# Transformer block: gated convolution, sliding-window grouped attention, squared-ReLU MLP, RMS norms

A Trainium2 kernel in raw Bass, and a series of changes to it. Each change is traced through the code, then its result is given.

Weight strips arrive by DMA in `raw`. The scalar engine copies each chunk to a high part in `wgt`, the vector engine subtracts to get the low part, and the tensor engine multiplies the parts as three matmuls. Most strips produce two 128-row halves in `bank[0]` and `bank[1]`; `half_ready` announces each half, and the engine named in `FREES` drains it and raises `free_act` or `free_dve` for that half. `transposed_strip` waits for the count that `frees` gives for the previous strip before it overwrites a bank. Attention runs in blocks of 128 queries and quads of four heads, in PSUM banks 2 to 7 and with further semaphores. All ordering between engines is by explicit semaphores, and many of the thresholds inside `Fori` loops are computed by `at` as linear functions of the loop register.

## The inputs

The reference program's inputs, by name, type and shape:

~~~text
x: float32 [1, 512, 1024]
attn_norm_g: float32 [1, 1024]
w_in: float32 [1, 1024, 6400]
conv_w: float32 [1, 3, 1024]
w_conv_out: float32 [1, 1024, 1024]
attn_sinks: float32 [1, 16]
rel_bias: float32 [32, 16]
w_attn_out: float32 [1, 1024, 1024]
w_o: float32 [1, 1024, 1024]
mlp_norm_g: float32 [1, 1024]
w_up: float32 [1, 1024, 4096]
w_down: float32 [1, 4096, 1024]
final_norm_g: float32 [1024]
~~~

## The kernel

This version passes the check below. Parts that the changes do not touch are left out, as marked.

~~~python
from contextlib import ExitStack
import numpy as np
import concourse.bass as bass
from concourse import mybir
F32 = mybir.dt.float32
F32R = mybir.dt.float32r
ALU = mybir.AluOpType
ACT = mybir.ActivationFunctionType
P = 128
D = 1024
T = 512
KT = D // P
TB = T // P
HEADS, KV, HD = 16, 2, 64
QUADS = 4
WINDOW, BUCKETS, MAX_DIST = 128, 32, 128
FF = 4 * D
EPS, NEG = 1e-6, -1e30
SCALE = HD ** -0.5
COL_B, COL_C, COL_X, COL_Q = 0, D, 2 * D, 3 * D
COL_KV = 4 * D
COL_GC = COL_KV + 2 * KV * HD
COL_GA = COL_GC + D
SC = 256
S_KV, S_Q = 0, 1
S_MIX = S_Q + 4
S_OUT = S_MIX + 3 * 4
S_WO = S_OUT + 4 * 4
S_MLP = S_WO + 4
STRIPS = S_MLP + 8 * 4
def t5_bucket(dist):
    n = np.maximum(dist, 0)
    exact = BUCKETS // 2
    ratio = np.log(np.maximum(n, exact).astype(np.float32) / exact) / np.log(MAX_DIST / exact)
    large = np.minimum(exact + (ratio * (BUCKETS - exact)).astype(np.int32), BUCKETS - 1)
    return np.where(n < exact, n, large)
def weight_slot(s):
    if s < S_MIX:
        return 0 if s == S_KV else (1, 2)[(s - S_Q) % 2]
    if s < S_OUT:
        return (1, 0, 2)[(s - S_MIX) % 3]
    return (1, 0, 2, 0)[(s - S_OUT) % 4]
def raw_slot(c):
    if c < 2 * S_Q:
        return 2 + c
    if c < 2 * S_MIX:
        return (c - 2 * S_Q) % 4
    if c < 2 * S_OUT:
        return (c - 2 * S_MIX) % 3
    return (0, 1, 3, 2)[(c - 2 * S_OUT) % 4]
def raw_uses(c):
    return sum(raw_slot(x) == raw_slot(c) for x in range(c + 1))
def raw_back(c):
    return next((d for d in range(1, c + 1) if raw_slot(c - d) == raw_slot(c)), None)
KINDS = (["kv"] + ["q"] * 4 + ["c", "x", "b"] * 4 + ["gc", "co", "ga", "ao"] * 4 + ["up"] * 16)
FREES = {"kv": "AD", "q": "AD", "c": "AA", "x": "DD", "b": "DD", "gc": "AA", "co": "DD", "ga": "AA",
         "ao": "DD", "up": "AA"}
def row_matrix(s):
    if S_WO <= s < S_MLP:
        return 0
    return (s - S_MLP) // 8 + 1 if s >= S_MLP and (s - S_MLP) % 8 >= 4 else None
def transposed_before(s):
    return sum(row_matrix(x) is None for x in range(s))
def frees(engine, half, t):
    return sum(FREES[KINDS[x]][half] == engine for x in range(t + 1))
class Pass:
    def __init__(self, reg, first, end):
        self.reg, self.first, self.end = reg, first, end
def at(f, x, step, it):
    if isinstance(it, int):
        return f(x + step * it)
    v = [f(x + step * i) for i in range(it.first, it.end)]
    slope = v[1] - v[0]
    assert all(b - a == slope for a, b in zip(v, v[1:]))
    return it.reg * slope + (v[0] - slope * it.first)
def keys_of(n):
    return ((1,), P) if isinstance(n, int) and n == 0 else ((0, 1), 0)
def index(it):
    return it if isinstance(it, int) else it.reg
def first_of(it):
    return it if isinstance(it, int) else it.first
def build(nc, x, attn_norm_g, w_in, conv_w, w_conv_out, attn_sinks, rel_bias, w_attn_out, w_o,
          mlp_norm_g, w_up, w_down, final_norm_g, out):
    ctx = ExitStack()
    with ctx:
        base = -(-nc.sbuf_base // 64) * 64
        top = [base]
        def place(name, shape, dt=F32, offset=None):
            size = 4 * int(np.prod(shape[1:]))
            if offset is None:
                offset = top[0]
                top[0] = -(-(offset + size) // 64) * 64
            return nc.alloc_sbuf_tensor_at(name, shape, dt, offset=offset)
# ... lines 94 to 142 left out
        bias_rows = nc.dram_tensor("bias_rows", (HEADS, 3 * P), F32)
        bank = [ctx.enter_context(nc.psum_tensor(f"bank{i}", [P, T], F32)) for i in range(8)]
        B_SC, B_PT, B_PV, B_VT = 2, 4, 6, 7
        def sem(name):
            return ctx.enter_context(nc.semaphore(name))
# ... lines 148 to 177 left out
        def wait(eng, s, value):
            if not isinstance(value, int) or value > 0:
                eng.wait_ge(s, value)
        def wait_apart(eng, s, value):
            wait(eng, s, value)
            if not isinstance(value, int):
                eng.sem_inc(passed, 1)
        def f32(ap):
            return ap.bitcast(F32)
        def cols(start, size):
            return bass.ds(start, size)
        block = ctx.enter_context(nc.Block())
        @block.sync
        def _(sp):
            def load_chunk(c, step, it, src):
                its = [it] if isinstance(it, int) else range(it.first, it.end)
                backs = [raw_back(c + step * i) for i in its]
                n = raw_slot(c + step * first_of(it))
                assert all(raw_slot(c + step * i) == n for i in its)
                if backs[0] is not None:
                    wait_apart(sp, lo_ready, at(lambda v: v - min(backs) + 1, c, step, it))
                dst = raw[n][:, :].rearrange("p (k n) -> p k n", k=src.shape[1])
                sp.dma_start(dst, src).then_inc(raw_in[n], 16)
            def load_t(s, step, it, w, col):
                v = w.rearrange("(k p) n -> p k n", p=P)
                for a in range(2):
                    load_chunk(2 * s + a, 2 * step, it, v[:, 4 * a:4 * a + 4, cols(col, SC)])
            def load_row(s, step, it, w, row_tile, col):
                v = w.rearrange("(k p) n -> p k n", p=P)
                for a in range(2):
                    load_chunk(2 * s + a, 2 * step, it, v[:, cols(row_tile + 2 * a, 2), col:col + 512])
# ... lines 209 to 239 left out
            for b in range(TB):
                for ch in range(2):
                    sp.wait_ge((out_left, out_right)[ch], b + 1)
                    sp.dma_start(out[b * P:(b + 1) * P, 512 * ch:512 * ch + 512],
                                 res[:, b, 512 * ch:512 * ch + 512]).then_inc(out_done, 16)
            sp.wait_ge(out_done, 16 * 2 * TB)
        @block.gpsimd
        def _(pool):
            g = nc.gpsimd
            g.memset(ident[:, :], 0.0).then_inc(ident_step, 1)
            g.memset(eps[:, :], EPS).then_inc(ident_step, 1)
            pool.wait_ge(ident_step, 2)
            g.affine_select(out=ident[:, :], in_=ident[:, :], compare_op=ALU.not_equal, fill=1.0, base=0,
# ... lines 253 to 266 left out
        N_ZEROED = 3
        @block.tensor
        def _(pe):
            mm = nc.tensor.matmul
            def transposed_strip(s, step, it, t, tstep, rhs, hooks={}, k_wait=None,
                                 bank_wait=None, by_chunk=False, swapped=False):
                first = first_of(it)
                w = wgt[weight_slot(s + step * first)][:, :, :].rearrange("p c (k n) -> p c k n", k=KT)
                quarters = [(j, e) for j in range(2) for e in range(2)]
                if by_chunk:
                    quarters = [(j, e) for e, j in quarters]
                for q, (j, e) in enumerate(quarters):
                    if e == 0 and t + tstep * first > 0:
                        who = FREES[KINDS[t - 1 + tstep * first]][j]
                        wait(pe, (free_act if who == "A" else free_dve)[j],
                             at(lambda v: frees(who, j, v), t - 1, tstep, it))
                    if e == 0 and bank_wait:
                        bank_wait(j)
                    if j == 0:
                        wait(pe, lo_ready, at(lambda v: 2 * v + e + 1, s, step, it))
                    for k in range(4 * e, 4 * e + 4):
                        if j == 0 and k_wait:
                            k_wait(k)
                        half = cols((1 - j if swapped else j) * P, P)
                        wh, wl = w[:, 0, k, half], w[:, 1, k, half]
                        mm(bank[j][:, :], wh, rhs[:, 0, k, :], start=(k == 0), stop=False)
                        mm(bank[j][:, :], wh, rhs[:, 1, k, :], start=False, stop=False)
                        last = mm(bank[j][:, :], wl, rhs[:, 0, k, :], start=False, stop=(k == KT - 1))
                    if e == 1:
                        last.then_inc(half_ready[j], 1)
                    for f in hooks.get(q, ()):
                        f()
            def row_strip(s, step, it, m, ch, kh, lhs, k_wait=None, hooks={}):
                w = wgt[weight_slot(s + step * first_of(it))][:, :, :].rearrange("p c (k n) -> p c k n", k=4)
                for b in range(TB):
# ... lines 302 to 304 left out
                    for kk in range(4):
                        k = 4 * kh + kk
                        if b == 0 and kk % 2 == 0:
                            wait(pe, lo_ready, at(lambda v: 2 * v + kk // 2 + 1, s, step, it))
                        if b == 0 and k_wait:
                            k_wait(k)
                        lh = lhs[:, 0, k, b * P:(b + 1) * P]
                        ll = lhs[:, 1, k, b * P:(b + 1) * P]
# ... lines 313 to 315 left out
                        if k == KT - 1:
                            last.then_inc(row_ready, 1)
                        elif kk == 3 and b == TB - 1:
                            last.then_inc(row_part, 1)
                    for f in hooks.get(b, ()):
                        f()
            def scores(n, qd):
                if qd == 0:
                    pe.wait_ge(free_dve[1], 1)
                    wait(pe, qs_ready, 2 * n + 2)
                wait(pe, logits, 4 * n + qd)
                kbs, lo = keys_of(n)
                keys = cols((n + kbs[0] - 1) * P, len(kbs) * P)
                for i in range(4):
                    head = 4 * qd + i
                    acc = bank[B_SC + i // 2][:, 256 * (i % 2) + lo:256 * (i % 2) + 256]
                    q = qs[:, head // 2, head % 2, :]
                    kg = head // (HEADS // KV)
                    mm(acc, q, khi[:, kg, keys], start=True, stop=False)
                    last = mm(acc, q, klo[:, kg, keys], start=False, stop=True)
                last.then_inc(qk_ready, 1)
            def transpose_probs(n, qd):
                wait(pe, p_ready, 4 * n + (qd + 1))
                wait(pe, pt_ready, 8 * n + 2 * qd)
                kbs, _ = keys_of(n)
                for kb in kbs:
                    for i in range(4):
                        c = 2 * (i % 2) + i // 2
                        last = nc.tensor.transpose(bank[B_PT + kb][:, c * P:(c + 1) * P],
                                                   pr[:, qd % 2, i, kb * P:(kb + 1) * P], ident[:, :])
                    last.then_inc(t_ready, 2 // len(kbs))
            def values(n, qd):
                wait(pe, pt_ready, 8 * n + (2 * qd + 2))
                if qd == 0:
                    wait(pe, vs_ready, n + 1)
                wait(pe, pv_out, 4 * n + qd)
                kg = qd // 2
                steps = [(kb, part) for kb in keys_of(n)[0] for part in range(2)]
                for e, (kb, part) in enumerate(steps):
                    last = mm(bank[B_PV][:, :], vs[:, kb, kg, :, :].rearrange("p a d -> p (a d)"), pt[:, part, kb, :],
                              start=(e == 0), stop=(e == len(steps) - 1))
                last.then_inc(pv_ready, 1)
            def x_transpose(b, k):
                return nc.tensor.transpose(bank[k][:, b * P:(b + 1) * P], xn[:, b, k * P:(k + 1) * P], ident[:, :])
            pe.wait_ge(ident_step, 3)
            for b in range(TB):
                pe.wait_ge(xn_ready, b + 1)
                for k in range(KT - 1):
                    x_transpose(b, k)
                if b == 0:
                    pe.wait_ge(rows_in, 16 * 3)
                    nc.tensor.transpose(bank[KT - 1][:, 0:5 * KT], prow[:, :],
                                        ident[0:5 * KT, 0:5 * KT]).then_inc(par_t, 1)
                    continue
                if b == 1:
                    pe.wait_ge(par_ready, 1)
                    x_transpose(0, KT - 1).then_inc(xt_ready, 1)
                x_transpose(b, KT - 1).then_inc(xt_ready, 1)
            def first_tile(k):
                pe.wait_ge(h_ready, k + 1)
            transposed_strip(S_KV, 0, 0, 0, 0, h, k_wait=first_tile, by_chunk=True, swapped=True)
            def value_transposes():
                pe.wait_ge(free_act[0], 1)
                for b in range(TB):
                    last = nc.tensor.transpose(bank[B_VT][:, b * P:(b + 1) * P], ty[:, 1, b * P:(b + 1) * P],
                                               ident[:, :])
                last.then_inc(vt_done, 1)
            with pe.Fori(0, 2) as i:
                it = Pass(i, 0, 2)
                transposed_strip(S_Q, 2, it, 1, 2, h)
                transposed_strip(S_Q + 1, 2, it, 2, 2, h)
            value_transposes()
            def mixer_block(n, it, before):
                def on(f, m, qd):
                    return lambda: f(m, qd)
                prev = before is not None
                transposed_strip(S_MIX, 3, it, 5, 3, h, hooks={
                    1: [on(values, before, 2)] if prev else [],
# ... lines 394 to 406 left out
            def branch_group(it, hooks={}):
                transposed_strip(S_OUT, 4, it, 17, 4, h, hooks=hooks)
                transposed_strip(S_OUT + 1, 4, it, 18, 4, ysplit,
                                 k_wait=lambda k: pe.wait_ge(sp_ready, k // 4 + 1) if k % 4 == 0 else None)
                transposed_strip(S_OUT + 2, 4, it, 19, 4, h)
                transposed_strip(S_OUT + 3, 4, it, 20, 4, asplit,
                                 k_wait=lambda k: pe.wait_ge(sp_ready, k // 4 + 3) if k % 4 == 0 else None)
            branch_group(0, {1: [lambda: values(3, 2), lambda: transpose_probs(3, 3)], 3: [lambda: values(3, 3)]})
            with pe.Fori(1, 4) as j:
                branch_group(Pass(j, 1, 4))
            def residual_transposes(b, ch):
                pe.wait_ge(row_free, 4 * ch + b + 1)
                if ch == 0 and b == 0:
                    pe.wait_ge(row_free, TB)
                if ch == 1 and b == 0:
                    pe.wait_ge(h2_ready, 4)
                for f in range(4):
                    last = nc.tensor.transpose(bank[4 + f][:, b * P:(b + 1) * P],
                                               res[:, b, 512 * ch + f * P:512 * ch + (f + 1) * P], ident[:, :])
                last.then_inc(rt_ready, 1)
            def rt(b, ch):
                return lambda: residual_transposes(b, ch)
            row_strip(S_WO, 0, 0, 0, 0, 0, mix, k_wait=lambda k: pe.wait_ge(mix_ready, k + 1))
            row_strip(S_WO + 1, 0, 0, 0, 0, 1, mix, k_wait=lambda k: pe.wait_ge(mix_ready, k + 1))
            row_strip(S_WO + 2, 0, 0, 0, 1, 0, mix, hooks={1: [rt(0, 0), rt(1, 0)], 2: [rt(2, 0), rt(3, 0)]})
            row_strip(S_WO + 3, 0, 0, 0, 1, 1, mix, hooks={1: [rt(0, 1)], 2: [rt(1, 1)], 3: [rt(2, 1)]})
            def mlp_quarter(it, hooks={}):
                for u in range(4):
                    transposed_strip(S_MLP + u, 8, it, 33 + u, 4, h, hooks=hooks if u == 0 else {},
                                     by_chunk=isinstance(it, int) and u == 0,
                                     k_wait=lambda k: pe.wait_ge(h2_ready, k + 1) if u == 0 else None,
                                     bank_wait=lambda j: pe.wait_ge(row_free, index(it) * 8 + (5 + j))
                                     if u == 0 else None)
                for u in range(4):
                    row_strip(S_MLP + 4 + u, 8, it, index(it) + 1, u // 2, u % 2, hid,
                              k_wait=lambda k: pe.wait_ge(hid_ready, index(it) * 8 + (k + 1)) if u < 2 else None)
            mlp_quarter(0, {0: [rt(3, 1)]})
            with pe.Fori(1, 4) as i:
                mlp_quarter(Pass(i, 1, 4))
        @block.scalar
        def _(act):
            a = nc.scalar.activation
            def slot_free(s, step, it):
                s1 = s + step * first_of(it)
                if s1 < 0:
                    return
                m = row_matrix(s1)
                if m is None:
                    wait(act, half_ready[1], at(lambda v: transposed_before(v) + 1, s, step, it))
                elif (s1 - S_WO) % 2 == 0:
                    wait(act, row_part, at(lambda v: 2 * row_matrix(v) + (v - S_WO) % 4 // 2 + 1, s, step, it))
                else:
                    wait(act, row_ready, at(lambda v: 8 * row_matrix(v) + 4 * ((v - S_WO) % 4 // 2) + 4, s, step, it))
            def hi_chunks(s, step=0, it=0, chunks=(0, 1)):
                s1 = s + step * first_of(it)
                for e in chunks:
                    c, c1 = 2 * s + e, 2 * s1 + e
                    wait(act, raw_in[raw_slot(c1)], at(lambda v: 16 * raw_uses(v), c, 2 * step, it))
                    if e == 0:
                        slot_free(s - 2, step, it)
                    a(wgt[weight_slot(s1)][:, 0, 1024 * e:1024 * e + 1024], raw[raw_slot(c1)][:, :],
                      ACT.Copy).then_inc(hi_ready, 1)
            act.dma_start(prow[0:KT, :], attn_norm_g.rearrange("a (k p) -> (a k) p", p=P)).then_inc(rows_in, 16)
            act.dma_start(prow[KT:2 * KT, :], mlp_norm_g.rearrange("a (k p) -> (a k) p", p=P)).then_inc(rows_in, 16)
            act.dma_start(prow[2 * KT:5 * KT, :], conv_w.rearrange("a t (k p) -> (a t k) p", p=P)).then_inc(rows_in, 16)
            scratch = tz[:, :, :].rearrange("p a n -> p (a n)")[:, 0:D]
            act.wait_ge(ident_step, 2)
            a(rms[:, 0, 0:1], eps[:, :], ACT.Sqrt)
            for b in range(TB):
                act.wait_ge(x_in[b], 16)
                a(ta[:, :, :].rearrange("p a n -> p (a n)"), xn[:, b, :], ACT.Square,
                  accum_out=ssq[:, b:b + 1]).then_inc(sq_done, 1)
                act.wait_ge(sq_done, b + 1)
                a(rms[:, 0, b:b + 1], ssq[:, b:b + 1], ACT.Sqrt, bias=eps[:, :], scale=1.0 / D).then_inc(root_done, 1)
            hi_chunks(S_KV, chunks=(0,))
            act.wait_ge(par_ready, 1)
            act.wait_ge(xt_ready, TB)
            for k in range(KT):
                if k == KT // 2:
                    hi_chunks(S_KV, chunks=(1,))
                a(h[:, 0, k, :], bank[k][:, :], ACT.Copy, scale=pcol[:, g1 + k:g1 + k + 1]).then_inc(h_hi, 1)
            hi_chunks(S_Q)
            act.wait_ge(half_ready[0], 1)
            a(ty[:, 1, :], bank[0][:, :], ACT.Copy).then_inc(free_act[0], 1)
            act.wait_ge(half_ready[1], 1)
            for kg in range(KV):
                for up in range(2):
                    a(khi[HD * up:HD * up + HD, kg, :], bank[1][HD * kg:HD * kg + HD, :], ACT.Copy,
                      scale=SCALE).then_inc(k_hi, 1)
            with act.Fori(0, 2) as i:
                for e in range(2):
                    hi_chunks(S_Q + 1 + e, 2, Pass(i, 0, 2))
                    act.wait_ge(half_ready[0], i * 2 + (2 + e))
                    a(qa[:, cols(i * 4 + 2 * e, 1), :], bank[0][:, :].rearrange("p (a n) -> p a n", a=1),
                      ACT.Copy).then_inc(free_act[0], 1)
            def stage_queries(n):
                wait(act, qk_ready, 4 * n)
                act.wait_ge(free_dve[1], frees("D", 1, S_MIX - 1))
                act.wait_ge(free_act[0], frees("A", 0, S_MIX - 1))
                for par in range(2):
                    half = slice(HD * par, HD * par + HD)
                    a(qs[half, :, par, ::-1], qa[half, :, cols(n * P, P)], ACT.Copy).then_inc(qs_hi, 1)
            def stage_values(n):
                if isinstance(n, int):
                    act.wait_ge(v_ready, 1)
                wait(act, pv_ready, 4 * n)
                kbs, _ = keys_of(n)
                blocks = cols(n + kbs[0] - 1, len(kbs))
                a(vs[:, kbs[0]:2, :, 0, :], vnat[:, blocks, :].rearrange("p b (g d) -> p b g d", g=KV),
                  ACT.Copy).then_inc(vs_hi, 1)
            def exponentials(n, qd):
                wait(act, shift_ready, 4 * n + (qd + 1))
                _, lo = keys_of(n)
                for i in range(4):
                    v = pr[:, qd % 2, i, lo:2 * P]
                    a(v, v, ACT.Exp, bias=neg_m[:, qd % 2, i:i + 1], accum_out=den[:, qd % 2, i:i + 1])
                a(snk_d[:, qd % 2, :], snk_d[:, qd % 2, :], ACT.Exp).then_inc(exp_ready, 1)
            def probs_hi(n, qd):
                wait(act, pv_ready, 4 * n + qd)
                kbs, _ = keys_of(n)
                for kb in kbs:
                    wait(act, t_ready, 8 * n + (2 * qd + kb + 1))
                    a(pt[:, 0, kb, :], bank[B_PT + kb][:, :], ACT.Copy).then_inc(pt_hi, 2 // len(kbs))
            def lo_share(n, qd):
                wait(act, pv_ready, 4 * n + (qd + 1))
                a(pv_low[:, :], bank[B_PV][HD:2 * HD, :], ACT.Copy).then_inc(low_out, 1)
            def mixer_block(n, it, before):
                if before is not None:
# ... lines 535 to 539 left out
                for j in range(2):
                    act.wait_ge(half_ready[j], at(lambda v: v + 1, 5, 3, it))
                    a(ta[:, j, :], bank[j][:, :], ACT.Copy).then_inc(free_act[j], 1)
                    if j == 0 and before is not None:
                        probs_hi(before, 3)
# ... lines 545 to 560 left out
            def split(dst, src, e):
                a(dst[:, 0, 4 * e:4 * e + 4, :], src[:, 4 * e:4 * e + 4, :], ACT.Copy).then_inc(sp_hi, 1)
            def gate(j, t, it):
                used = at(lambda v: frees("D", j, v - 1), t, 4, it)
                act.wait_ge(half_ready[j], at(lambda v: v + 1, t, 4, it))
                act.wait_ge(free_dve[j], used)
                a(ta[:, j, :], bank[j][:, :], ACT.Sigmoid).then_inc(free_act[j], 1)
            def branch_group(it, first):
                if first:
                    probs_hi(3, 2)
                hi_chunks(S_OUT + 1, 4, it)
                if first:
                    act.wait_ge(free_dve[1], frees("D", 1, 16))
                    act.wait_ge(vs_ready, TB)
                    act.wait_ge(logits, QUADS * TB)
# ... lines 576 to 593 left out
                for j in range(2):
                    act.wait_ge(mix_f, index(it) * 2 + (j + 1))
                    a(mix[:, 0, cols(index(it) * 2 + j, 1), :], ty[:, j:j + 1, :], ACT.Copy).then_inc(mix_hi, 1)
            branch_group(0, True)
            with act.Fori(1, 4) as j:
                branch_group(Pass(j, 1, 4), False)
            a(rms3[:, 1, 0:1], eps[:, :], ACT.Sqrt)
            def norm_hi(ch):
                act.wait_ge(rt_ready, TB * (ch + 1))
                for f in range(4):
                    k = 4 * ch + f
                    a(h[:, 0, k, :], bank[4 + f][:, :], ACT.Copy, scale=pcol[:, g2 + k:g2 + k + 1]).then_inc(h2_hi, 1)
            hi_chunks(S_WO + 1)
            act.wait_ge(half_ready[1], transposed_before(S_WO))
            act.dma_start(res[:, :, :], x.rearrange("(b p) n -> p b n", p=P)).then_inc(res_in, 16)
            act.dma_start(gfin[:, :], bass.AP(final_norm_g.tensor, 0, [[0, P], [1, D]])).then_inc(res_in, 16)
            hi_chunks(S_WO + 2)
# ... lines 611 to 614 left out
            def mlp_quarter(it, first=False, last=False):
                for u in range(4):
                    hi_chunks(S_MLP + u + 1, 8, it)
                    for j in range(2):
                        act.wait_ge(half_ready[j], at(lambda v: v + 1, 33 + u, 4, it))
                        a(ta[:, j, :], bank[j][:, :], ACT.Relu).then_inc(free_act[j], 1)
                        act.wait_ge(sqr, index(it) * 8 + (2 * u + j + 1))
                        a(hid[:, 0, 2 * u + j, :], ty[:, j, :], ACT.Copy).then_inc(hid_hi, 1)
                    if first and u == 0:
                        for b in range(TB):
                            act.wait_ge(ss2_ready, b) if b else None
                            a(scratch, res[:, b, :], ACT.Square, accum_out=ss2[:, b:b + 1]).then_inc(ss2_ready, 1)
                for u in range(4):
                    if not (last and u == 3):
                        hi_chunks(S_MLP + u + 5, 8, it)
                    if last and u == 1:
                        for b in range(TB):
                            act.wait_ge(row_free, 8 * 4 + b + 1)
                            if b:
                                act.wait_ge(ss3_ready, b)
                            a(scratch[:, 0:512], res[:, b, 0:512], ACT.Square,
                              accum_out=ss3[:, 0, b:b + 1]).then_inc(ss3_ready, 1)
                        act.wait_ge(ss3_ready, TB)
                        a(rms3[:, 0, :], ss3[:, 0, :], ACT.Identity, bias=eps[:, :],
                          scale=1.0 / D).then_inc(root3_part, 1)
                    if last and u == 3:
                        act.wait_ge(root3_part, 1)
                        for b in range(TB):
                            act.wait_ge(row_free, 8 * 4 + 4 + b + 1)
                            act.wait_ge(ss3_ready, TB + b)
                            a(scratch[:, 0:512], res[:, b, 512:D], ACT.Square,
                              accum_out=ss3[:, 1, b:b + 1]).then_inc(ss3_ready, 1)
                            act.wait_ge(ss3_ready, TB + b + 1)
                            a(rms3[:, 1, b:b + 1], ss3[:, 1, b:b + 1], ACT.Sqrt, bias=rms3[:, 0, b:b + 1],
                              scale=1.0 / D).then_inc(root3_done, 1)
                            act.wait_ge(gained, b + 1)
                            act.wait_ge(fin_step, b + 1)
                            a(res[:, b, 0:512], res[:, b, 0:512], ACT.Copy,
                              scale=rms3[:, 2, b:b + 1]).then_inc(out_left, 1)
            mlp_quarter(0, first=True)
            with act.Fori(1, 3) as i:
                mlp_quarter(Pass(i, 1, 3))
            mlp_quarter(3, last=True)
        @block.vector
        def _(dve):
            v = nc.vector
            def lo_chunks(s, step=0, it=0, chunks=(0, 1)):
                s1 = s + step * first_of(it)
                for e in chunks:
                    wait(dve, hi_ready, at(lambda w: 2 * w + e + 1, s, step, it))
                    w = wgt[weight_slot(s1)]
                    v.tensor_tensor(w[:, 1, 1024 * e:1024 * e + 1024], raw[raw_slot(2 * s1 + e)][:, :],
                                    f32(w[:, 0, 1024 * e:1024 * e + 1024]), ALU.subtract).then_inc(lo_ready, 1)
            for b in range(TB):
                dve.wait_ge(root_done, b + 1)
                v.reciprocal(rms[:, 1, b:b + 1], rms[:, 0, b:b + 1]).then_inc(rms_step, 1)
                dve.wait_ge(rms_step, b + 1)
                v.tensor_scalar(xn[:, b, :], xn[:, b, :], rms[:, 1, b:b + 1], None, ALU.mult).then_inc(xn_ready, 1)
                if b == 1:
                    dve.wait_ge(par_t, 1)
# ... lines 675 to 679 left out
                dve.wait_ge(h_hi, k + 1)
                v.scalar_tensor_tensor(out=h[:, 1, k, :], in0=bank[k][:, :], scalar=pcol[:, g1 + k:g1 + k + 1],
                                       in1=f32(h[:, 0, k, :]), op0=ALU.mult, op1=ALU.subtract).then_inc(h_ready, 1)
            lo_chunks(S_Q)
            for kg in range(KV):
                src = slice(HD * kg, HD * kg + HD)
                dve.wait_ge(k_hi, 2 * kg + 2)
                for up in range(2):
                    i = v.scalar_tensor_tensor(out=klo[HD * up:HD * up + HD, kg, :], in0=bank[1][src, :],
                                               scalar=SCALE, in1=f32(khi[src, kg, :]), op0=ALU.mult,
                                               op1=ALU.subtract)
            i.then_inc(free_dve[1], 1)
            with dve.Fori(0, 2) as i:
                for e in range(2):
                    lo_chunks(S_Q + 1 + e, 2, Pass(i, 0, 2))
                    dve.wait_ge(half_ready[1], i * 2 + (2 + e))
                    v.tensor_copy(qa[:, cols(i * 4 + (2 * e + 1), 1), :],
                                  bank[1][:, :].rearrange("p (a n) -> p a n", a=1)).then_inc(free_dve[1], 1)
            dve.wait_ge(vt_done, 1)
            v.tensor_copy(vnat[:, :, :], bank[B_VT][:, :].rearrange("p (b n) -> p b n", b=TB)).then_inc(v_ready, 1)
            def stage_queries(n):
                for par in range(2):
                    half, other = slice(HD * par, HD * par + HD), slice(HD - HD * par, 2 * HD - HD * par)
                    wait(dve, qs_hi, 2 * n + (par + 1))
                    v.tensor_tensor(qs[other, :, par, ::-1], qa[half, :, cols(n * P, P)], f32(qs[half, :, par, ::-1]),
                                    ALU.subtract).then_inc(qs_ready, 1)
            def stage_values(n):
                wait(dve, vs_hi, n + 1)
                for kb in keys_of(n)[0]:
                    i = v.tensor_tensor(vs[:, kb, :, 1, :],
                                        vnat[:, cols(n + kb - 1, 1), :].rearrange("p b (g d) -> p (b g) d", g=KV),
                                        f32(vs[:, kb, :, 0, :]), ALU.subtract)
                i.then_inc(vs_ready, 1)
            def add_bias(n, qd):
                wait_apart(dve, qk_ready, 4 * n + (qd + 1))
                _, lo = keys_of(n)
                for i in range(4):
                    head = 4 * qd + i
                    i_ = v.tensor_tensor_reduce(
                        out=pr[:, qd % 2, i, lo:2 * P],
                        in0=bank[B_SC + i // 2][:, 256 * (i % 2) + lo:256 * (i % 2) + 256],
                        in1=bias[:, head, lo:2 * P], scale=1.0, scalar=sink[:, head:head + 1], op0=ALU.add,
                        op1=ALU.max, accum_out=top_m[:, qd % 2, i:i + 1])
                i_.then_inc(logits, 1)
                wait(dve, logits, 4 * n + (qd + 1))
                v.tensor_scalar(neg_m[:, qd % 2, :], top_m[:, qd % 2, :], -1.0, None, ALU.mult)
                v.tensor_tensor(snk_d[:, qd % 2, :], sink[:, 4 * qd:4 * qd + 4], top_m[:, qd % 2, :],
                                ALU.subtract).then_inc(shift_ready, 1)
            def normalise(n, qd):
                s = qd % 2
                wait(dve, exp_ready, 4 * n + (qd + 1))
                v.tensor_tensor(tot[:, s, :], den[:, s, :], snk_d[:, s, :], ALU.add).then_inc(tot_ready, 1)
                wait(dve, tot_ready, 4 * n + (qd + 1))
                v.reciprocal(rec[:, s, :], tot[:, s, :]).then_inc(rec_ready, 1)
                wait(dve, rec_ready, 4 * n + (qd + 1))
                _, lo = keys_of(n)
                for i in range(4):
                    w = pr[:, s, i, lo:2 * P]
                    i_ = v.tensor_scalar(w, w, rec[:, s, i:i + 1], None, ALU.mult)
                i_.then_inc(p_ready, 1)
            def probs_lo(n, qd):
                kbs, _ = keys_of(n)
                for kb in kbs:
                    wait(dve, pt_hi, 8 * n + (2 * qd + kb + 1))
                    v.tensor_tensor(pt[:, 1, kb, :], bank[B_PT + kb][:, :], f32(pt[:, 0, kb, :]),
                                    ALU.subtract).then_inc(pt_ready, 2 // len(kbs))
            def attention_out(n, qd):
                wait_apart(dve, low_out, 4 * n + (qd + 1))
                for par in range(2):
                    hi, lo = (t[0:HD, 256 * par:256 * par + 256].rearrange("p (a n) -> p a n", a=2)[:, :, ::-1]
                              for t in (bank[B_PV], pv_low))
                    i = v.tensor_tensor(qa[HD * par:HD * par + HD, 2 * qd:2 * qd + 2, cols(n * P, P)], hi, lo, ALU.add)
                i.then_inc(pv_out, 1)
            def conv(n, it, j):
                dve.wait_ge(half_ready[j], at(lambda w: w + 1, 6, 3, it))
                dve.wait_ge(free_act[j], at(lambda w: frees("A", j, w), 5, 3, it))
                v.tensor_tensor(tz[:, j, 2:T + 2], bank[j][:, :], ta[:, j, :], ALU.mult).then_inc(free_dve[j], 1)
                dve.wait_ge(free_dve[j], at(lambda w: frees("D", j, w), 6, 3, it))
                def tap(i):
                    return pcol[:, cols(n * 2 + (j + (2 + i) * KT), 1)]
                v.tensor_scalar(ty[:, j, :], tz[:, j, 2:T + 2], tap(2), None, ALU.mult).then_inc(conv1, 1)
                for i in (1, 0):
                    dve.wait_ge(conv1, n * 6 + (3 * j + 2 - i))
                    v.scalar_tensor_tensor(out=ty[:, j, :], in0=tz[:, j, i:T + i], scalar=tap(i), in1=ty[:, j, :],
                                           op0=ALU.mult, op1=ALU.add).then_inc(conv1, 1)
            def conv_gate(n, it, j):
                dve.wait_ge(half_ready[j], at(lambda w: w + 1, 7, 3, it))
                wait(dve, conv1, n * 6 + (3 * j + 3))
                v.tensor_tensor(y[:, cols(n * 2 + j, 1), :], bank[j][:, :].rearrange("p (a n) -> p a n", a=1),
                                ty[:, j:j + 1, :], ALU.mult).then_inc(free_dve[j], 1)
            def mixer_block(n, it, before):
                first = before is None
# ... lines 772 to 805 left out
            def split(dst, src, e, done):
                dve.wait_ge(sp_hi, done + 1)
                v.tensor_tensor(dst[:, 1, 4 * e:4 * e + 4, :], src[:, 4 * e:4 * e + 4, :],
                                f32(dst[:, 0, 4 * e:4 * e + 4, :]), ALU.subtract).then_inc(sp_ready, 1)
            def branch_group(it, first):
# ... lines 811 to 824 left out
                for j in range(2):
                    dve.wait_ge(half_ready[j], at(lambda w: w + 1, 18, 4, it))
                    dve.wait_ge(free_act[j], at(lambda w: frees("A", j, w), 17, 4, it))
                    v.tensor_tensor(tz[:, j, 0:T], bank[j][:, :], ta[:, j, :], ALU.mult).then_inc(free_dve[j], 1)
                lo_chunks(S_OUT + 3, 4, it)
                lo_chunks(S_OUT + 4, 4, it)
                for j in range(2):
                    dve.wait_ge(half_ready[j], at(lambda w: w + 1, 20, 4, it))
                    dve.wait_ge(free_act[j], at(lambda w: frees("A", j, w), 19, 4, it))
                    v.tensor_tensor(ty[:, j, :], bank[j][:, :], ta[:, j, :], ALU.mult).then_inc(free_dve[j], 1)
# ... lines 835 to 843 left out
            def norm_lo(ch):
                for f in range(4):
                    k = 4 * ch + f
                    dve.wait_ge(h2_hi, k + 1)
                    v.scalar_tensor_tensor(out=h[:, 1, k, :], in0=bank[4 + f][:, :], scalar=pcol[:, g2 + k:g2 + k + 1],
                                           in1=f32(h[:, 0, k, :]), op0=ALU.mult, op1=ALU.subtract).then_inc(h2_ready, 1)
            def add_mixers(ch):
                for b in range(TB):
                    dve.wait_ge(row_ready, 4 * ch + b + 1)
                    r = res[:, b, 512 * ch:512 * ch + 512]
                    v.tensor_tensor(r, bank[4 + b if ch == 0 else b][:, :], r, ALU.add).then_inc(row_free, 1)
# ... lines 855 to 863 left out
            def add_mlp(i, ch, b):
                wait(dve, row_ready, i * 8 + (8 + 4 * ch + b + 1))
                r = res[:, b, 512 * ch:512 * ch + 512]
                v.scalar_tensor_tensor(out=r, in0=bank[4 + b if ch == 0 else b][:, :], scalar=rr2[:, 1, b:b + 1],
                                       in1=r, op0=ALU.mult, op1=ALU.add).then_inc(row_free, 1)
            def final_norm(b):
                dve.wait_ge(root3_done, b + 1)
                v.reciprocal(rms3[:, 2, b:b + 1], rms3[:, 1, b:b + 1]).then_inc(fin_step, 1)
                dve.wait_ge(fin_step, b + 1)
                r = res[:, b, 512:D]
                v.scalar_tensor_tensor(out=r, in0=r, scalar=rms3[:, 2, b:b + 1], in1=gfin[:, 512:D],
                                       op0=ALU.mult, op1=ALU.mult).then_inc(out_right, 1)
            def mlp_quarter(it, first=False, last=False):
                i = index(it)
                for u in range(4):
                    lo_chunks(S_MLP + u + 1, 8, it)
                    for j in range(2):
                        dve.wait_ge(free_act[j], at(lambda w: frees("A", j, w), 33 + u, 4, it))
                        v.tensor_tensor(ty[:, j, :], ta[:, j, :], ta[:, j, :], ALU.mult).then_inc(sqr, 1)
                        wait(dve, sqr, i * 8 + (2 * u + j + 1))
                        wait(dve, hid_hi, i * 8 + (2 * u + j + 1))
                        v.tensor_tensor(hid[:, 1, 2 * u + j, :], ty[:, j, :], f32(hid[:, 0, 2 * u + j, :]),
                                        ALU.subtract).then_inc(hid_ready, 1)
                    if first and u == 0:
                        dve.wait_ge(ss2_ready, TB)
                        v.tensor_scalar(rr2[:, 0, :], ss2[:, :], 1.0 / D, EPS, ALU.mult, ALU.add).then_inc(rr2_step, 1)
                        dve.wait_ge(rr2_step, 1)
                        v.reciprocal(rr2[:, 1, :], rr2[:, 0, :]).then_inc(rr2_step, 1)
                        dve.wait_ge(rr2_step, 2)
                for u in range(4):
                    if not (last and u == 3):
                        lo_chunks(S_MLP + u + 5, 8, it)
                    if last and u == 2:
                        for b in range(TB):
                            dve.wait_ge(ss3_ready, b + 1)
                            r = res[:, b, 0:512]
                            v.tensor_tensor(r, r, gfin[:, 0:512], ALU.mult).then_inc(gained, 1)
                    if u % 2 == 1:
                        for b in range(TB):
                            add_mlp(i, u // 2, b)
                            if last and u == 3:
                                final_norm(b)
# ... lines 906 to 909 left out
INPUTS = ["x", "attn_norm_g", "w_in", "conv_w", "w_conv_out", "attn_sinks", "rel_bias", "w_attn_out", "w_o",
          "mlp_norm_g", "w_up", "w_down", "final_norm_g"]
def kernel(**inputs):
# ... lines 913 to 916 left out
    for name in INPUTS:
        v = np.ascontiguousarray(inputs[name])
        arrays[f"in_{name}"] = v
        t = nc.dram_tensor(f"in_{name}", v.shape, mybir.dt.from_np(v.dtype), kind="ExternalInput").ap()
        drop = name in ("x", "w_in", "w_conv_out", "w_attn_out", "w_o", "w_up", "w_down")
        args.append(t.rearrange("a b c -> (a b) c") if drop else t)
    result = nc.dram_tensor("out_0", (1, T, D), F32, kind="ExternalOutput").ap()
# ... lines 924 to 927 left out
~~~

## The check

Each version is built for the chip and then run in the instruction-level simulator with its race detector on. The run must end, and the outputs must be finite and agree with the reference within bounds. A version can fail by a data race (a PSUM bank conflict among them), a semaphore race, a deadlock, NaN or inf, wrong values, a read of memory that it has not written, or a refusal by the build. The simulator fills memory that was never written with NaN and refuses most reads of bytes that still belong to an earlier tile.

## Change 1, to the kernel above

~~~diff
--- before.py
+++ after.py
@@ -337,20 +337,19 @@
             def transpose_probs(n, qd):
                 wait(pe, p_ready, 4 * n + (qd + 1))
                 wait(pe, pt_ready, 8 * n + 2 * qd)
-                kbs, _ = keys_of(n)
-                for kb in kbs:
+                for kb in range(2):
                     for i in range(4):
                         c = 2 * (i % 2) + i // 2
                         last = nc.tensor.transpose(bank[B_PT + kb][:, c * P:(c + 1) * P],
                                                    pr[:, qd % 2, i, kb * P:(kb + 1) * P], ident[:, :])
-                    last.then_inc(t_ready, 2 // len(kbs))
+                    last.then_inc(t_ready, 1)
             def values(n, qd):
                 wait(pe, pt_ready, 8 * n + (2 * qd + 2))
                 if qd == 0:
                     wait(pe, vs_ready, n + 1)
                 wait(pe, pv_out, 4 * n + qd)
                 kg = qd // 2
-                steps = [(kb, part) for kb in keys_of(n)[0] for part in range(2)]
+                steps = [(kb, part) for kb in range(2) for part in range(2)]
                 for e, (kb, part) in enumerate(steps):
                     last = mm(bank[B_PV][:, :], vs[:, kb, kg, :, :].rearrange("p a d -> p (a d)"), pt[:, part, kb, :],
                               start=(e == 0), stop=(e == len(steps) - 1))
@@ -373,9 +372,9 @@
                 x_transpose(b, KT - 1).then_inc(xt_ready, 1)
             def first_tile(k):
                 pe.wait_ge(h_ready, k + 1)
-            transposed_strip(S_KV, 0, 0, 0, 0, h, k_wait=first_tile, by_chunk=True, swapped=True)
+            transposed_strip(S_KV, 0, 0, 0, 0, h, k_wait=first_tile)
             def value_transposes():
-                pe.wait_ge(free_act[0], 1)
+                pe.wait_ge(free_act[1], 1)
                 for b in range(TB):
                     last = nc.tensor.transpose(bank[B_VT][:, b * P:(b + 1) * P], ty[:, 1, b * P:(b + 1) * P],
                                                ident[:, :])
~~~

The change makes `transpose_probs` and `values` process both key blocks for every `n`, drops `by_chunk` and `swapped` from the `S_KV` strip, and has `value_transposes` wait on `free_act[1]`. Two things are to be checked: whether key block 0 of `pr`, `pt` and `vs` holds written, correct data when `n` is 0, and whether `free_act[1]` reaches 1 independently of anything the tensor engine issues after `value_transposes`.

For `n` equal to 0, `keys_of` returns `((1,), P)`. `add_bias` then writes `pr` from column 128, `probs_hi` and `probs_lo` loop over block 1 alone, and `stage_values` fills `vs[:, kbs[0]:2, ...]`. None of these writers touches block 0, which the new `range(2)` loops read. That read stands behind `value_transposes()` in the tensor stream. Dropping `swapped` also exchanges what `bank[0]` and `bank[1]` hold under unchanged readers, so keys and values trade places; only finished outputs would show it.

`FREES` gives half 1 of "kv" and "q" to the vector engine, so those five strips raise `free_dve[1]`. The earliest increment of `free_act[1]` in the scalar stream is in `mixer_block`, behind its `j` 0 wait for `half_ready[0]` at 5 + 1 = 6 or more.

Before `value_transposes` the tensor engine raises `half_ready[0]` once for `S_KV` and four times for queries: 5. The sixth belongs to the `S_MIX` strip, issued afterwards. The tensor engine waits for `free_act[1]`, still 0; the scalar engine waits for the sixth half. The circle is closed before either other fault can show.

Verdict: it deadlocks.

Result: the version deadlocked.

~~~text
DeadlockException: Deadlock detected!
simulate(): machine quiescent with 16 timeline(s) still parked — deadlock:
  Core 0: PE waits for ACT, ACT waits for PE.
  The program has branches, so an instruction said to be still to come may never run.
  Core 0: PE is stuck at I-729 (Matmult, kernel.py:379): free_act1 (Sem120) is 0 and must be >= 1. ACT I-3100 (Activation, kernel.py:541) would add 1, but comes 1 instruction after I-3098, where ACT is stuck; 17 more instructions would add to it.
  Core 0: ACT is stuck at I-3098 (Activation, kernel.py:541): half_ready0 (Sem117) is 5 and must be >= 6. PE I-759 (Matmult, kernel.py:294) would add 1, but comes 28 instructions after I-729, where PE is 
~~~

## Change 2, to the kernel above

~~~diff
--- before.py
+++ after.py
@@ -53,7 +53,7 @@
 def raw_back(c):
     return next((d for d in range(1, c + 1) if raw_slot(c - d) == raw_slot(c)), None)
 KINDS = (["kv"] + ["q"] * 4 + ["c", "x", "b"] * 4 + ["gc", "co", "ga", "ao"] * 4 + ["up"] * 16)
-FREES = {"kv": "AD", "q": "AD", "c": "AA", "x": "DD", "b": "DD", "gc": "AA", "co": "DD", "ga": "AA",
+FREES = {"kv": "AD", "q": "DA", "c": "AA", "x": "DD", "b": "DD", "gc": "AA", "co": "DD", "ga": "AA",
          "ao": "DD", "up": "AA"}
 def row_matrix(s):
     if S_WO <= s < S_MLP:
@@ -474,8 +474,7 @@
             a(rms[:, 0, 0:1], eps[:, :], ACT.Sqrt)
             for b in range(TB):
                 act.wait_ge(x_in[b], 16)
-                a(ta[:, :, :].rearrange("p a n -> p (a n)"), xn[:, b, :], ACT.Square,
-                  accum_out=ssq[:, b:b + 1]).then_inc(sq_done, 1)
+                a(ta[:, :, :].rearrange("p a n -> p (a n)"), xn[:, b, :], ACT.Square, accum_out=ssq[:, b:b + 1]).then_inc(sq_done, 1)
                 act.wait_ge(sq_done, b + 1)
                 a(rms[:, 0, b:b + 1], ssq[:, b:b + 1], ACT.Sqrt, bias=eps[:, :], scale=1.0 / D).then_inc(root_done, 1)
             hi_chunks(S_KV, chunks=(0,))
@@ -496,13 +495,13 @@
             with act.Fori(0, 2) as i:
                 for e in range(2):
                     hi_chunks(S_Q + 1 + e, 2, Pass(i, 0, 2))
-                    act.wait_ge(half_ready[0], i * 2 + (2 + e))
-                    a(qa[:, cols(i * 4 + 2 * e, 1), :], bank[0][:, :].rearrange("p (a n) -> p a n", a=1),
-                      ACT.Copy).then_inc(free_act[0], 1)
+                    act.wait_ge(half_ready[1], i * 2 + (2 + e))
+                    a(qa[:, cols(i * 4 + (2 * e + 1), 1), :], bank[1][:, :].rearrange("p (a n) -> p a n", a=1),
+                      ACT.Copy).then_inc(free_act[1], 1)
             def stage_queries(n):
                 wait(act, qk_ready, 4 * n)
-                act.wait_ge(free_dve[1], frees("D", 1, S_MIX - 1))
-                act.wait_ge(free_act[0], frees("A", 0, S_MIX - 1))
+                act.wait_ge(free_dve[0], frees("D", 0, S_MIX - 1))
+                act.wait_ge(free_act[1], frees("A", 1, S_MIX - 1))
                 for par in range(2):
                     half = slice(HD * par, HD * par + HD)
                     a(qs[half, :, par, ::-1], qa[half, :, cols(n * P, P)], ACT.Copy).then_inc(qs_hi, 1)
@@ -632,25 +631,21 @@
                             act.wait_ge(row_free, 8 * 4 + b + 1)
                             if b:
                                 act.wait_ge(ss3_ready, b)
-                            a(scratch[:, 0:512], res[:, b, 0:512], ACT.Square,
-                              accum_out=ss3[:, 0, b:b + 1]).then_inc(ss3_ready, 1)
+                            a(scratch[:, 0:512], res[:, b, 0:512], ACT.Square, accum_out=ss3[:, 0, b:b + 1]).then_inc(ss3_ready, 1)
                         act.wait_ge(ss3_ready, TB)
-                        a(rms3[:, 0, :], ss3[:, 0, :], ACT.Identity, bias=eps[:, :],
-                          scale=1.0 / D).then_inc(root3_part, 1)
+                        a(rms3[:, 0, :], ss3[:, 0, :], ACT.Identity, bias=eps[:, :], scale=1.0 / D).then_inc(root3_part, 1)
                     if last and u == 3:
                         act.wait_ge(root3_part, 1)
                         for b in range(TB):
                             act.wait_ge(row_free, 8 * 4 + 4 + b + 1)
                             act.wait_ge(ss3_ready, TB + b)
-                            a(scratch[:, 0:512], res[:, b, 512:D], ACT.Square,
-                              accum_out=ss3[:, 1, b:b + 1]).then_inc(ss3_ready, 1)
+                            a(scratch[:, 0:512], res[:, b, 512:D], ACT.Square, accum_out=ss3[:, 1, b:b + 1]).then_inc(ss3_ready, 1)
                             act.wait_ge(ss3_ready, TB + b + 1)
                             a(rms3[:, 1, b:b + 1], ss3[:, 1, b:b + 1], ACT.Sqrt, bias=rms3[:, 0, b:b + 1],
                               scale=1.0 / D).then_inc(root3_done, 1)
                             act.wait_ge(gained, b + 1)
                             act.wait_ge(fin_step, b + 1)
-                            a(res[:, b, 0:512], res[:, b, 0:512], ACT.Copy,
-                              scale=rms3[:, 2, b:b + 1]).then_inc(out_left, 1)
+                            a(res[:, b, 0:512], res[:, b, 0:512], ACT.Copy, scale=rms3[:, 2, b:b + 1]).then_inc(out_left, 1)
             mlp_quarter(0, first=True)
             with act.Fori(1, 3) as i:
                 mlp_quarter(Pass(i, 1, 3))
@@ -692,9 +687,9 @@
             with dve.Fori(0, 2) as i:
                 for e in range(2):
                     lo_chunks(S_Q + 1 + e, 2, Pass(i, 0, 2))
-                    dve.wait_ge(half_ready[1], i * 2 + (2 + e))
-                    v.tensor_copy(qa[:, cols(i * 4 + (2 * e + 1), 1), :],
-                                  bank[1][:, :].rearrange("p (a n) -> p a n", a=1)).then_inc(free_dve[1], 1)
+                    dve.wait_ge(half_ready[0], i * 2 + (2 + e))
+                    v.tensor_copy(qa[:, cols(i * 4 + 2 * e, 1), :], bank[0][:, :].rearrange("p (a n) -> p a n", a=1)
+                                  ).then_inc(free_dve[0], 1)
             dve.wait_ge(vt_done, 1)
             v.tensor_copy(vnat[:, :, :], bank[B_VT][:, :].rearrange("p (b n) -> p b n", b=TB)).then_inc(v_ready, 1)
             def stage_queries(n):
@@ -716,8 +711,7 @@
                 for i in range(4):
                     head = 4 * qd + i
                     i_ = v.tensor_tensor_reduce(
-                        out=pr[:, qd % 2, i, lo:2 * P],
-                        in0=bank[B_SC + i // 2][:, 256 * (i % 2) + lo:256 * (i % 2) + 256],
+                        out=pr[:, qd % 2, i, lo:2 * P], in0=bank[B_SC + i // 2][:, 256 * (i % 2) + lo:256 * (i % 2) + 256],
                         in1=bias[:, head, lo:2 * P], scale=1.0, scalar=sink[:, head:head + 1], op0=ALU.add,
                         op1=ALU.max, accum_out=top_m[:, qd % 2, i:i + 1])
                 i_.then_inc(logits, 1)
~~~

The change swaps the engines that copy the two query banks into `qa`, with `FREES["q"]`, the semaphores and the scalar engine's `stage_queries` waits altered to match, and rewraps some calls. Two things are to be checked: whether `transposed_strip` waits for the last reader of each bank in both passes of its query `Fori`, and whether the `stage_queries` waits cover every copy into `qa`.

`transposed_strip` picks `who` once, from `KINDS[t - 1 + tstep * first]`. In the query `Fori` `first` is 0, so the strip called with `t` 1 takes "kv": the scalar engine for half 0. Its threshold, `frees("A", 0, v)` for `v` 0 and 2, is 1 in both passes now that queries are "DA". In pass 1 the last reader of `bank[0]` is the vector engine's copy of query strip 2, signalled on `free_dve[0]`, yet the wait is `free_act[0]` at 1, met before the loop.

The remaining wait is `lo_ready` at 7, the first low chunk of strip 3. The vector engine issues that chunk ahead of the copy, so nothing holds the matmul's write to `bank[0]` until the copy has read it. The Trainium skill's page "PSUM — Partial Sum Buffer" makes that pair a collision. Half 1 has the same hole, but `quarters` reaches bank 0 first.

In `stage_queries` both thresholds are 4. Four vector copies fill columns 0, 2, 4, 6 and four scalar copies 1, 3, 5, 7, one increment each, so those waits cover `qa`.

Verdict: it fails with a data race.

Result: the version failed with a data race.

~~~text
PsumBankConflict: PSUM bank conflict (core 0): PE WRITE(bank0) and the earlier DVE READ(bank0) both use PSUM bank 0, partitions 0-31, and nothing orders them: the earlier instruction is DVE instruction #31 and engine PE is only synchronized with DVE instructions through #29. Two engines may not access one 2048-byte PSUM bank within the same 32-partition quadrant at the same time, reads included and whether or not their bytes overlap (here partitions 0-127 on DVE and 0-127 on PE): the bank is one single-ported RAM per partition and the hardware does not arbitrate. On trn2 the NEFF runs to completion and NRT reports TRAINIUM_NC_ERROR_TYPE_PSUM_COLLISION (NRT_EXEC_COMPLETED_WITH_ERR, code 1004), a colliding read can return corrupted data and a colliding Activation or DVE write is mostly dropped; measured for every pairing of a PE write, an Activation read or write and a DVE read or write in one block, clean across quadrants and across banks. Order the two with a semaphore wait, or put them on different banks. (neuron-cc's scheduler fences such pairs, in a pass concourse does not run; Tile serializes the accesses to each PSUM bank.)
[cut]
~~~

## Change 3, to the kernel above

~~~diff
--- before.py
+++ after.py
@@ -474,8 +474,7 @@
             a(rms[:, 0, 0:1], eps[:, :], ACT.Sqrt)
             for b in range(TB):
                 act.wait_ge(x_in[b], 16)
-                a(ta[:, :, :].rearrange("p a n -> p (a n)"), xn[:, b, :], ACT.Square,
-                  accum_out=ssq[:, b:b + 1]).then_inc(sq_done, 1)
+                a(ta[:, :, :].rearrange("p a n -> p (a n)"), xn[:, b, :], ACT.Square, accum_out=ssq[:, b:b + 1]).then_inc(sq_done, 1)
                 act.wait_ge(sq_done, b + 1)
                 a(rms[:, 0, b:b + 1], ssq[:, b:b + 1], ACT.Sqrt, bias=eps[:, :], scale=1.0 / D).then_inc(root_done, 1)
             hi_chunks(S_KV, chunks=(0,))
@@ -496,13 +495,13 @@
             with act.Fori(0, 2) as i:
                 for e in range(2):
                     hi_chunks(S_Q + 1 + e, 2, Pass(i, 0, 2))
-                    act.wait_ge(half_ready[0], i * 2 + (2 + e))
-                    a(qa[:, cols(i * 4 + 2 * e, 1), :], bank[0][:, :].rearrange("p (a n) -> p a n", a=1),
-                      ACT.Copy).then_inc(free_act[0], 1)
+                    act.wait_ge(half_ready[1], i * 2 + (2 + e))
+                    a(qa[:, cols(i * 4 + (2 * e + 1), 1), :], bank[1][:, :].rearrange("p (a n) -> p a n", a=1),
+                      ACT.Copy).then_inc(free_act[1], 1)
             def stage_queries(n):
                 wait(act, qk_ready, 4 * n)
-                act.wait_ge(free_dve[1], frees("D", 1, S_MIX - 1))
-                act.wait_ge(free_act[0], frees("A", 0, S_MIX - 1))
+                act.wait_ge(free_dve[0], frees("D", 0, S_MIX - 1))
+                act.wait_ge(free_act[1], frees("A", 1, S_MIX - 1))
                 for par in range(2):
                     half = slice(HD * par, HD * par + HD)
                     a(qs[half, :, par, ::-1], qa[half, :, cols(n * P, P)], ACT.Copy).then_inc(qs_hi, 1)
@@ -632,25 +631,21 @@
                             act.wait_ge(row_free, 8 * 4 + b + 1)
                             if b:
                                 act.wait_ge(ss3_ready, b)
-                            a(scratch[:, 0:512], res[:, b, 0:512], ACT.Square,
-                              accum_out=ss3[:, 0, b:b + 1]).then_inc(ss3_ready, 1)
+                            a(scratch[:, 0:512], res[:, b, 0:512], ACT.Square, accum_out=ss3[:, 0, b:b + 1]).then_inc(ss3_ready, 1)
                         act.wait_ge(ss3_ready, TB)
-                        a(rms3[:, 0, :], ss3[:, 0, :], ACT.Identity, bias=eps[:, :],
-                          scale=1.0 / D).then_inc(root3_part, 1)
+                        a(rms3[:, 0, :], ss3[:, 0, :], ACT.Identity, bias=eps[:, :], scale=1.0 / D).then_inc(root3_part, 1)
                     if last and u == 3:
                         act.wait_ge(root3_part, 1)
                         for b in range(TB):
                             act.wait_ge(row_free, 8 * 4 + 4 + b + 1)
                             act.wait_ge(ss3_ready, TB + b)
-                            a(scratch[:, 0:512], res[:, b, 512:D], ACT.Square,
-                              accum_out=ss3[:, 1, b:b + 1]).then_inc(ss3_ready, 1)
+                            a(scratch[:, 0:512], res[:, b, 512:D], ACT.Square, accum_out=ss3[:, 1, b:b + 1]).then_inc(ss3_ready, 1)
                             act.wait_ge(ss3_ready, TB + b + 1)
                             a(rms3[:, 1, b:b + 1], ss3[:, 1, b:b + 1], ACT.Sqrt, bias=rms3[:, 0, b:b + 1],
                               scale=1.0 / D).then_inc(root3_done, 1)
                             act.wait_ge(gained, b + 1)
                             act.wait_ge(fin_step, b + 1)
-                            a(res[:, b, 0:512], res[:, b, 0:512], ACT.Copy,
-                              scale=rms3[:, 2, b:b + 1]).then_inc(out_left, 1)
+                            a(res[:, b, 0:512], res[:, b, 0:512], ACT.Copy, scale=rms3[:, 2, b:b + 1]).then_inc(out_left, 1)
             mlp_quarter(0, first=True)
             with act.Fori(1, 3) as i:
                 mlp_quarter(Pass(i, 1, 3))
@@ -692,9 +687,9 @@
             with dve.Fori(0, 2) as i:
                 for e in range(2):
                     lo_chunks(S_Q + 1 + e, 2, Pass(i, 0, 2))
-                    dve.wait_ge(half_ready[1], i * 2 + (2 + e))
-                    v.tensor_copy(qa[:, cols(i * 4 + (2 * e + 1), 1), :],
-                                  bank[1][:, :].rearrange("p (a n) -> p a n", a=1)).then_inc(free_dve[1], 1)
+                    dve.wait_ge(half_ready[0], i * 2 + (2 + e))
+                    v.tensor_copy(qa[:, cols(i * 4 + 2 * e, 1), :], bank[0][:, :].rearrange("p (a n) -> p a n", a=1)
+                                  ).then_inc(free_dve[0], 1)
             dve.wait_ge(vt_done, 1)
             v.tensor_copy(vnat[:, :, :], bank[B_VT][:, :].rearrange("p (b n) -> p b n", b=TB)).then_inc(v_ready, 1)
             def stage_queries(n):
@@ -716,8 +711,7 @@
                 for i in range(4):
                     head = 4 * qd + i
                     i_ = v.tensor_tensor_reduce(
-                        out=pr[:, qd % 2, i, lo:2 * P],
-                        in0=bank[B_SC + i // 2][:, 256 * (i % 2) + lo:256 * (i % 2) + 256],
+                        out=pr[:, qd % 2, i, lo:2 * P], in0=bank[B_SC + i // 2][:, 256 * (i % 2) + lo:256 * (i % 2) + 256],
                         in1=bias[:, head, lo:2 * P], scale=1.0, scalar=sink[:, head:head + 1], op0=ALU.add,
                         op1=ALU.max, accum_out=top_m[:, qd % 2, i:i + 1])
                 i_.then_inc(logits, 1)
~~~

The change has the scalar engine copy `bank[1]` and the vector engine copy `bank[0]` into `qa`, signalling `free_act[1]` and `free_dve[0]`, points the scalar engine's `stage_queries` waits at those semaphores, and rewraps some calls. Two things are to be checked: whether the `stage_queries` thresholds cover every copy into `qa`, and whether each semaphore `transposed_strip` waits on reaches the count `frees` gives.

`FREES["q"]` is still "AD", and strip 0 is also "AD". Hence `frees("D", 0, S_MIX - 1)` counts 0 over strips 0 to 4, and `frees("A", 1, S_MIX - 1)` also counts 0. Both `stage_queries` waits therefore hold nothing back, although four copies per engine write `qa`. That is a missing order, but it lies after the query loop in the scalar stream.

In pass 0 of the loop, strip `t` 1 waits on "kv": `free_act[0]` and `free_dve[1]` at 1, both met. It brings each `half_ready` to 2, and the copies raise `free_act[1]` and `free_dve[0]` to 1. Strip `t` 2 then reads "A" for half 0 and waits for `free_act[0]` at `frees("A", 0, 1)` = 2. Only the copy into `ty` has raised it, so it is 1.

The next increment of `free_act[0]` is in `mixer_block`, after the scalar loop. The scalar engine is at `e` 1, waiting for `half_ready[1]` at 3, and the vector engine for `half_ready[0]` at 3. Strip `t` 2 must supply both, so no engine in the circle can move.

Verdict: it deadlocks.

Result: the version deadlocked.

~~~text
DeadlockException: Deadlock detected!
simulate(): machine quiescent with 5 timeline(s) still parked — deadlock:
  Core 0: PE waits for ACT, ACT waits for PE.
  The program has branches, so an instruction said to be still to come may never run.
  Core 0: PE is stuck at I-672 (RegisterAlu, just before kernel.py:292): free_act0 (Sem119) is 1 and must be >= 2. ACT I-3084 (Activation, kernel.py:541) would add 1, but comes 10 instructions after I-5019, where ACT is stuck; 17 more instructions would add to it.
  Core 0: ACT is stuck at I-5019 (FusedRegOps, just before kernel.py:499): half_ready1 (Sem118) is 2 and must be >= 3. PE I-667 (Matmult, kernel.py:294) adds 1 on each pass of its loop, and PE is stuck in that loop at I-672; 23 more instructions would add to it.
[cut]
~~~
